# A change to a kernel

A Trainium2 kernel in raw Bass. Each change is traced through the code before it is run; then its result is given, and at the end why.

## The inputs

From the reference program:

~~~python
D_MODEL = 1024
BATCH = 1
SEQ = 512
DEPTH = 1
GRID_W = 64
Q_BLOCK = 128
ROPE_THETA = 10000.0
EPS = 1e-6
H_A = 8
QK_NOPE = 64
QK_ROPE = 32
V_DIM_A = 64
Q_LORA = 256
KV_LORA = 128
H_B = 8
KV_B = 2
HD_B = 64
D_FF = 4 * D_MODEL
PLE_DIM = 256
IN_SPLITS = [Q_LORA, KV_LORA + QK_ROPE, H_B * HD_B, KV_B * HD_B, KV_B * HD_B, D_MODEL, D_MODEL]
D_IN = sum(IN_SPLITS)
DEPTH_2 = 2
N_A_LAYERS = DEPTH_2 // 2
N_B_LAYERS = DEPTH_2 - N_A_LAYERS
GDN_HEADS = 8
GDN_DK = 128
GDN_DV = 128
GDN_QK_WIDTH = GDN_HEADS * GDN_DK
GDN_V_WIDTH = GDN_HEADS * GDN_DV
GDN_CONV = 4
GDN_CHUNK = 64
GDN_IN_WIDTH = 2 * GDN_QK_WIDTH + 2 * GDN_V_WIDTH + 2 * GDN_HEADS
FOX_HEADS = 16
FOX_HD = 64
FOX_WIDTH = FOX_HEADS * FOX_HD
FOX_QBLOCK = 128
KV_WIDTH = 2 * FOX_WIDTH + FOX_HEADS
D_FF_2 = int(math.ceil(8 * D_MODEL / 3 / 256) * 256)
RMS_EPS = 1e-6
_drawn_inputs = setup_inputs
def setup_inputs(seed=0):
    out = dict(first_inputs(seed))
    for name, value in second_inputs(seed + 1).items():
        if name != "x":
            out[name + "_2"] = value
    return out
def setup_inputs(seed=0):
    import zlib
    import numpy as np
    out = dict(_drawn_inputs(seed))
    spreads = {}
    factors = {'g_mix': 4.895, 'g_qa': 8.0, 'g_kva': 5.612, 'g_qn': 8.0, 'g_kn': 8.0, 'g_ple': 25.83}
    for name, (base, spread) in spreads.items():
        noise = np.random.default_rng([zlib.crc32(name.encode()), seed]).standard_normal(out[name].shape)
        drawn = base * np.exp(spread * noise) if base else spread * noise
        out[name] = __import__('jax').numpy.asarray(drawn.astype(out[name].dtype))
    for name, factor in factors.items():
        out[name] = (out[name] * factor).astype(out[name].dtype)
    return out
~~~

## The kernel

This version passes the check below. Parts that the changes do not touch are left out, as marked.

~~~python
import math
import numpy as np
P = 128
T = 512
TT = T // P
D = 1024
DT = D // P
EPS = 1e-6
GRID_W = 64
ROPE_THETA = 10000.0
HEADS = 8
NOPE, ROPE, DV_A = 64, 32, 64
# ... lines 13 to 27 left out
SOLVE = 32
# ... lines 29 to 88 left out
class Stage:
# ... lines 90 to 93 left out
    def sem(self, name):
        s = self.stack.enter_context(self.nc.semaphore(f"{self.label}_{name}"))
        self.sems.append(s)
        return s
# ... lines 98 to 117 left out
class Weights:
    def __init__(self, nc, enter, plan, packed):
# ... lines 120 to 124 left out
        self.high = enter(nc.sbuf_tensor("weights_high", [P, 2, CHUNK], f32r))
        self.low = enter(nc.sbuf_tensor("weights_low", [P, 2, CHUNK], f32r))
        self.loaded = [enter(nc.semaphore(f"weights_loaded_{s}")) for s in range(2)]
        self.high_ready = enter(nc.semaphore("weights_high_ready"))
# ... lines 129 to 302 left out
def build_program(nc, w, plan, constants, tables, out):
# ... lines 304 to 320 left out
    with ctx:
        weights = Weights(nc, enter, plan, w["weights"])
        const = enter(nc.sbuf_tensor("const", [P, N_SMALL_CONST], f32))
        gains = enter(nc.sbuf_tensor("gains", [P, N_GAINS], f32))
        conv = enter(nc.sbuf_tensor("conv", [P, N_CONV], f32))
        x = enter(nc.sbuf_tensor("x_stream", [P, DT, T], f32))
        square_sum = enter(nc.sbuf_tensor("square_sum", [P, T], f32))
        psum = enter(nc.psum_tensor("psum", [P, 8, T], f32))
# ... lines 329 to 332 left out
        def gain(name, tile=0):
            at = GAIN_AT[name] + tile
            return gains[:, at:at + 1]
        def product(bank, w_parts, a_parts, first, last):
            (wh, wl), (ah, al) = w_parts, a_parts
# ... lines 338 to 353 stand in the diff
            q_a, k_a = place("q_a", 64, [P, HEADS, T]), place("k_a", 80, [P, HEADS, T])
            v_a, qk_b, v_b = place("v_a", 96, [P, TT, HEADS * DV_A]), place("qk_b", 104, [P, 6, T]), place("v_b", 116, [P, TT, KV_B * HD_B])
            front(gates, split, q_a, k_a, v_a, qk_b, v_b)
            attention("attn", [LatentPair(n, q_a, k_a, v_a) for n in range(HEADS // 2)]
                      + [GroupedPair(n, qk_b, v_b) for n in range(HEADS // 2)], split, at=118)
        def front(gates, split, q_a, k_a, v_a, qk_b, v_b):
# ... lines 360 to 371 left out
            lower, upper = slice(0, HD_B), slice(HD_B, P)
# ... lines 373 to 379 left out
            with stage("front", 152) as s:
                entry = NextEntry(s, "mixer", lambda t: gain("g_mix", t), split, factor, 6, 7, squares)
                latent_stat, head_stat = s.sbuf("latent_stat", [P, 3, 2 * TT], f32), s.sbuf("head_stat", [P, 3, 6 * TT * 2], f32)
                const_in, gains_in, conv_in, table_in = [s.sem(n) for n in ("const_in", "gains_in", "conv_in", "table_in")]
                x_in = [s.sem(f"x_in_{n}") for n in range(4)]
                freed, k_read, tanh_ready = s.sem("freed"), s.sem("k_read"), s.sem("tanh_ready")
                values_turned, values_read = s.sem("values_turned"), s.sem("values_read")
                (latent_squared, latent_added, latent_summed, latent_mean, latent_root, latent_inverted, latent_spread,
                 latent_scaled, latent_high, latent_low) = [s.sem("latent_" + n) for n in (
                    "squared", "added", "summed", "mean", "root", "inverted", "spread", "scaled", "high", "low")]
                head_squared, head_summed, head_mean, head_root, head_inverted, head_spread, normed = [s.sem("head_" + n) for n in (
                    "squared", "summed", "mean", "root", "inverted", "spread", "normed")]
                swapped, scaled, turned_scaled, in_place = [s.sem(n) for n in ("swapped", "scaled", "turned_scaled", "in_place")]
# ... lines 393 to 399 left out
                with nc.Block() as block:
# ... lines 401 to 414 left out
                    def _(pe):
# ... lines 416 to 421 left out
                        def latent_sums():
                            for tile, source, ready in ((0, squares[:, 0, :], 1), (1, turned[:, 0, :], None)):
                                if ready is not None:
# ... lines 425 to 491 left out
                        for n in range(Q_TILES):
                            bank = free(first_q + n)
# ... lines 494 to 520 left out
                    def _(act):
# ... lines 522 to 541 left out
                        for n in range(3):
                            target = q_split[:, 0, n, :] if n < 2 else kv_split[:, 0, :]
                            act.wait_ge(latent_scaled, n + 1)
                            nc.scalar.copy(target, ring[n]).then_inc(latent_high, 1)
# ... lines 546 to 587 left out
                    def _(dve):
# ... lines 589 to 593 left out
                        def rope_tile(n):
                            tile, buffer, at, scale = jobs[n]
# ... lines 596 to 659 left out
                        for n in range(Q_TILES):
                            bank = (first_q + n) % 4
# ... lines 662 to 698 left out
        def attention(label, pairs, out_split, forget=False, prob=None, decayed=None, at=None):
# ... lines 700 to 702 left out
            with stage(label, at) as s:
# ... lines 704 to 706 left out
                (scored, max_ready, exp_ready, inverted, normed, turned, turned_act, attended, high_ready,
                 stored) = [s.sem(n) for n in (
                    "scored", "max_ready", "exp_ready", "inverted", "normed", "turned", "turned_act", "attended",
                    "high_ready", "stored")]
                if forget:
                    identity_16 = s.sbuf("identity_16", [P, P], bf16)
                    bias_16 = s.sbuf("bias_16", [P, P], bf16)
                    bias_ready = s.sem("bias_ready")
# ... lines 715 to 722 left out
                with nc.Block() as block:
# ... lines 724 to 818 left out
                    def _(act):
# ... lines 820 to 822 left out
                        def exponent(step):
# ... lines 824 to 827 left out
                            for head in range(2):
# ... lines 829 to 833 left out
                                nc.scalar.activation(prob_tiles[:, u % 6, 0:n], source, ACT.Exp, bias=small[:, 0, u:u + 1],
                                                     scale=-1.0 if forget else 1.0,
# ... lines 836 to 888 left out
        def whole_tile(chunk, m, bank, split):
            high, low = weights.parts(Chunk(chunk), DT)
            sl = slice(m * P, (m + 1) * P)
            for k in range(DT):
                last = product(psum[:, bank, :], (high[:, k, sl], low[:, k, sl]),
                               (split[:, 0, k, :], split[:, 1, k, :]), k == 0, k == DT - 1)
            last.then_inc(weights.products, 1)
        class NextEntry:
            def __init__(self, s, prefix, gain_at, split, factor, sum_bank, spread_bank, squares=None, root=True):
                self.gain_at, self.split, self.factor, self.squares, self.root_taken = gain_at, split, factor, squares, root
                self.sum_bank, self.spread_bank = sum_bank, spread_bank
                self.stat = s.sbuf(prefix + "_entry_stat", [P, 4, TT], f32)
# ... lines 901 to 910 stand in the diff
                                               in1=self.split[:, 0, k, :].bitcast(f32), op0=ALU.mult,
                                               op1=ALU.subtract).then_inc(self.low_done, 1)
            def square(self, act, k):
                ring = self.squares.shape[1]
                if k > ring:
                    act.wait_ge(self.accumulated, k - ring)
                target = square_sum[:] if k == 0 else self.squares[:, k % ring, :]
                nc.scalar.activation(target, x[:, k, :], ACT.Square).then_inc(self.squared, 1)
            def accumulate(self, dve, k):
                if k == 0:
                    return
                dve.wait_ge(self.squared, k + 1)
                if k >= 2:
# ... lines 924 to 930 stand in the diff
                        if not 0 <= k < DT or 2 * c >= len(banks):
                            continue
                        if k == 0:
                            pe.wait_ge(weights.low_ready, start + c + 1)
# ... lines 935 to 941 stand in the diff
                            last = product(psum[:, banks[2 * c + m], :], (high[:, k, sl], low[:, k, sl]),
                                           (self.split[:, 0, k, :], self.split[:, 1, k, :]), k == 0, k == DT - 1)
                            if k == DT - 1:
                                last.then_inc(weights.products, 1)
            def sum_squares(self, pe, accumulated=None):
                pe.wait_ge(self.accumulated if accumulated is None else accumulated, DT - 1)
# ... lines 948 to 951 left out
            def spread_factor(self, pe):
# ... lines 953 to 956 left out
                last.then_inc(self.spread, 1)
# ... lines 958 to 960 left out
            def copy_factor(self, act):
                act.wait_ge(self.spread, 1)
# ... lines 963 to 973 left out
        class Merge:
            def __init__(self, s, attended, gates, merged, part):
                self.attended, self.gates, self.merged, self.part, self.start = attended, gates, merged, part, weights.start["merge"]
                self.product_read, self.summed, self.high_ready, self.low_done = [
                    s.sem(f"merge_{n}") for n in ("product_read", "summed", "high_ready", "low_done")]
            def sync(self, sp):
                weights.load_for(sp, "merge")
            def tensor(self, pe):
                for i in range(2):
                    for c in range(2):
# ... lines 984 to 986 left out
                        for m in range(4):
                            if i == 1:
                                pe.wait_ge(self.product_read, 4 * c + m + 1)
                            sl = slice(m * P, (m + 1) * P)
                            for k in range(4):
                                a = 4 * c + k
                                last = product(psum[:, 4 * c + m, :], (high[:, k, sl], low[:, k, sl]),
                                               (self.attended[:, 0, a, :], self.attended[:, 1, a, :]), k == 0, k == 3)
                            last.then_inc(weights.products, 1)
            def scalar(self, act):
                weights.split_high(act, Chunk(self.start + 1))
                for i in range(2):
                    weights.split_high(act, Chunk(self.start + 2 * i + 2))
                    for m in range(4):
                        act.wait_ge(self.summed, 4 * i + m + 1)
                        nc.scalar.activation(self.merged[:, 0, 4 * i + m, :], self.part[:, 0, m, :], ACT.Copy,
                                             scale=0.5).then_inc(self.high_ready, 1)
                    weights.split_high(act, Chunk(self.start + 2 * i + 3))
            def vector(self, dve):
                def gate(i, c, m):
                    chunk = self.start + 2 * i + c
                    dve.wait_ge(weights.products, weights.tiles_before[chunk] + m + 1)
                    if i == 1:
                        dve.wait_ge(self.low_done if c == 0 else self.summed, m + 1)
                    nc.vector.scalar_tensor_tensor(out=self.part[:, c, m, :], in0=self.gates[:, DT * c + 4 * i + m, :], scalar=1.0,
                                                   in1=psum[:, 4 * c + m, :], op0=ALU.add, op1=ALU.mult).then_inc(self.product_read, 1)
                def low(i, m):
                    dve.wait_ge(self.high_ready, 4 * i + m + 1)
                    nc.vector.scalar_tensor_tensor(out=self.merged[:, 1, 4 * i + m, :], in0=self.part[:, 0, m, :], scalar=0.5,
                                                   in1=self.merged[:, 0, 4 * i + m, :].bitcast(f32),
                                                   op0=ALU.mult, op1=ALU.subtract).then_inc(self.low_done, 1)
# ... lines 1018 to 1031 left out
        class MixerOut:
            def __init__(self, s, merge, entry):
                self.merge, self.entry, self.start = merge, entry, weights.start["mixer_out"]
                self.added = s.sem("mixer_added")
            def sync(self, sp):
                weights.load_for(sp, "mixer_out")
            def tensor(self, pe):
# ... lines 1039 to 1045 left out
                for t in range(2, DT):
                    if t % 2 == 0:
                        pe.wait_ge(weights.low_ready, start + t // 2 + 1)
                    if t >= 4:
                        pe.wait_ge(self.added, t - 3)
                    whole_tile(start + t // 2, t % 2, t % 4, merged)
            def scalar(self, act):
                for t in range(DT):
                    act.wait_ge(self.added, t + 1)
# ... lines 1055 to 1058 left out
            def vector(self, dve):
# ... lines 1060 to 1062 left out
                for t in range(DT):
                    dve.wait_ge(weights.products, weights.tiles_before[self.start] + t + 1)
                    nc.vector.tensor_tensor(out=x[:, t, :], in0=psum[:, t % 4, :], in1=x[:, t, :], op=ALU.add).then_inc(self.added, 1)
# ... lines 1066 to 1071 left out
        class Mlp:
            half_tiles, half_chunks = 16, 8
            out_bank = (6, 7, 4, 5, 0, 1, 2, 3)
            def __init__(self, s, before, entry, following, embedding, hidden_high, hidden_low, rings):
# ... lines 1076 to 1079 left out
                self.rectified, self.squared, self.high_ready, self.hidden_ready, self.read, self.added = [s.sem(f"mlp_{n}") for n in (
# ... lines 1081 to 1091 left out
            def tensor(self, pe):
# ... lines 1093 to 1103 left out
                def down(half, c):
# ... lines 1105 to 1107 left out
                    for m in range(DT):
# ... lines 1109 to 1115 left out
                        sl = slice(m * P, (m + 1) * P)
# ... lines 1117 to 1121 left out
                pe.wait_ge(self.before.added, 6)
# ... lines 1123 to 1162 left out
            def vector(self, dve):
                def scale(half, m):
# ... lines 1165 to 1217 left out
            def high(self, act):
                act.wait_ge(self.p_in, 16)
                for t in range(2):
                    nc.scalar.copy(self.p_split[:, 0, t, :], self.p_tiles[:, t, :]).then_inc(self.high_ready, 1)
# ... lines 1222 to 1239 left out
        class PleGate:
# ... lines 1241 to 1249 left out
            def tensor(self, pe):
                bank = Mlp.out_bank
# ... lines 1252 to 1267 left out
            def scalar(self, act):
# ... lines 1269 to 1274 left out
                for t in range(DT + 1):
                    if t < DT:
# ... lines 1277 to 1279 left out
                        nc.scalar.activation(self.tanh[:, t % 2, :], self.pre[:, t % 2, :], ACT.Tanh, scale=0.5).then_inc(self.tanh_ready, 1)
                    if 1 <= t < DT:
                        act.wait_ge(self.added, t)
# ... lines 1283 to 1286 left out
                act.wait_ge(self.added, DT)
                self.following.square(act, DT - 1)
                self.following.first_high(act, DT - 1)
            def vector(self, dve):
# ... lines 1291 to 1294 left out
                for t in range(DT + 2):
# ... lines 1296 to 1303 left out
                    if 1 <= t <= DT:
                        dve.wait_ge(self.tanh_ready, t)
                        if t >= 3:
                            dve.wait_ge(self.added, t - 2)
# ... lines 1308 to 1311 left out
                        nc.vector.tensor_tensor(out=x[:, t - 1, :], in0=x[:, t - 1, :], in1=self.gated[:, (t - 1) % 2, :],
                                                op=ALU.add).then_inc(self.added, 1)
# ... lines 1314 to 1318 left out
        class FinalEntry:
            sum_bank, factor_bank, residual_bank = 6, 7, 6
            def __init__(self, s, first_split, split, scratch, residual_factor):
# ... lines 1322 to 1326 left out
                (self.gains_ready, self.first_high_done, self.first_low_done, self.squared, self.gain_squared, self.accumulated,
                 self.gain_accumulated, self.summed, self.steps, self.rooted, self.inverted, self.spread, self.factor_ready,
                 self.residual_spread, self.residual_ready, self.scaled, self.high_done, self.low_done) = [s.sem(f"final_{n}") for n in (
# ... lines 1330 to 1336 left out
            def first_high(self, act, t):
                if t == 0:
                    act.wait_ge(self.gains_ready, 1)
                nc.scalar.activation(self.first_split[:, 0, t, :], x[:, t, :], ACT.Copy,
                                     scale=self.gains[:, t:t + 1]).then_inc(self.first_high_done, 1)
# ... lines 1342 to 1348 left out
            def square(self, act, t):
# ... lines 1350 to 1353 left out
                nc.scalar.activation(self.gain_sum if t == 0 else self.gain_squares[:, t % 2, :], x[:, t, :], ACT.Square,
                                     scale=gain("g_final", t)).then_inc(self.gain_squared, 1)
# ... lines 1356 to 1395 left out
            def spread_factors(self, pe):
# ... lines 1397 to 1400 left out
                last.then_inc(self.spread, 1)
# ... lines 1402 to 1406 left out
            def copy_factor(self, act):
                act.wait_ge(self.spread, 1)
# ... lines 1409 to 1412 left out
            def high(self, act, t):
                act.wait_ge(self.scaled, t + 1)
                nc.scalar.copy(self.split[:, 0, t, :], self.ring[:, t % 4, :]).then_inc(self.high_done, 1)
            def operand(self, dve):
                dve.wait_ge(self.factor_ready, 1)
                for t in range(DT + 1):
                    if t < DT:
                        nc.vector.scalar_tensor_tensor(out=self.ring[:, t % 4, :], in0=x[:, t, :], scalar=self.gains[:, t:t + 1],
                                                       in1=self.factor, op0=ALU.mult, op1=ALU.mult).then_inc(self.scaled, 1)
                    if t >= 1:
                        dve.wait_ge(self.high_done, t)
                        nc.vector.tensor_tensor(out=self.split[:, 1, t - 1, :], in0=self.ring[:, (t - 1) % 4, :],
                                                in1=self.split[:, 0, t - 1, :].bitcast(f32), op=ALU.subtract).then_inc(self.low_done, 1)
# ... lines 1426 to 1430 left out
        class Closing:
            def __init__(self, s, prefix, gain_after, out_bank, last_tiles, ring, factor, following,
                         next_chunk, next_squares, floor=None):
                self.gain_after, self.out_bank, self.last_tiles, self.floor = gain_after, out_bank, last_tiles, floor
                self.entry, self.next_chunk, self.next_squares = following, next_chunk, next_squares
                self.squares, self.saved_tiles, self.scaled = ring[:, 0:2, :], ring[:, 2:4, :], ring[:, 4:8, :]
                self.factor = factor
                self.stat = s.sbuf(prefix + "_closing_stat", [P, 4, TT], f32)
                (self.squared, self.accumulated, self.saved, self.summed, self.mean, self.root, self.inverted) = [
                    s.sem(f"{prefix}_{n}") for n in (
# ... lines 1441 to 1446 stand in the diff
                pe.wait_ge(self.saved, 1)
                pe.wait_ge(self.accumulated, DT - 2)
                for j in range(TT):
                    last = nc.tensor.matmul(psum[:, self.out_bank[0], j:j + 1], square_sum[:, j * P:(j + 1) * P], ones, start=True, stop=True)
# ... lines 1451 to 1453 left out
                for j in range(TT):
                    last = nc.tensor.matmul(psum[:, self.out_bank[1], j:j + 1], self.squares[:, (DT - 1) % 2, j * P:(j + 1) * P], ones,
# ... lines 1456 to 1458 left out
                bank = self.out_bank[1]
                for j in range(TT):
                    last = nc.tensor.transpose(psum[:, bank, j * P:(j + 1) * P], self.stat[:, 2, j:j + 1].broadcast_to([P, P]),
                                            identity)
                last.then_inc(self.spread, 1)
            def load_roots(self, act):
                nc.scalar.activation(self.stat[:, 3, 0:1], ones, ACT.Sqrt)
            def square(self, act, m):
# ... lines 1467 to 1469 left out
                target = square_sum[:] if m == 0 else self.squares[:, m % 2, :]
                nc.scalar.activation(target, psum[:, self.out_bank[m], :], ACT.Square).then_inc(self.squared, 1)
                if m < 2:
                    nc.scalar.activation(self.saved_tiles[:, m, :], psum[:, self.out_bank[m], :], ACT.Copy,
                                         scale=self.gain_after(m)).then_inc(self.saved, 1)
# ... lines 1475 to 1485 stand in the diff
                dve.wait_ge(self.squared, m + 1)
                if m >= 2:
                    dve.wait_ge(self.accumulated, m - 1)
                nc.vector.tensor_tensor(out=square_sum[:], in0=square_sum[:], in1=self.squares[:, m % 2, :],
                                        op=ALU.add).then_inc(self.accumulated, 1)
            def factors(self, dve):
                stat = self.stat
                dve.wait_ge(self.part_summed, 1)
                part = psum[:, self.out_bank[0], 0:TT]
                if self.floor is None:
# ... lines 1496 to 1500 left out
                dve.wait_ge(self.summed, 1)
                nc.vector.scalar_tensor_tensor(out=stat[:, 0, :], in0=psum[:, self.out_bank[1], 0:TT], scalar=1.0 / D, in1=stat[:, 0, :],
                                               op0=ALU.mult, op1=ALU.add).then_inc(self.mean, 1)
                dve.wait_ge(self.root, 1)
# ... lines 1505 to 1515 stand in the diff
                                            op=ALU.mult).then_inc(self.scaled_ready, 1)
                    return
                nc.vector.scalar_tensor_tensor(out=target, in0=psum[:, self.out_bank[m], :], scalar=self.gain_after(m),
                                               in1=self.factor[:], op0=ALU.mult, op1=ALU.mult).then_inc(self.scaled_ready, 1)
            def add(self, dve, m, added):
                dve.wait_ge(self.scaled_ready, m + 1)
# ... lines 1522 to 1528 stand in the diff
                    self.add(dve, m, self.added)
                for m in (DT - 2, DT - 1):
                    self.entry.low(dve, m)
                for m in range(1, DT):
# ... lines 1533 to 1537 left out
        class TokenClosing:
            def __init__(self, s, banks, last_tiles, floor, turned_x, end_gain, results, junk):
                self.banks, self.last_tiles, self.floor = banks, last_tiles, floor
                self.turned_x, self.end_gain, self.results, self.junk = turned_x, end_gain, results, junk
                self.stat = s.sbuf("end_stat", [P, 5, 2 * TT], f32)
                (self.gain_in, self.x_turned, self.x_kept, self.squared, self.total, self.mean, self.rooted, self.inverted, self.scaled,
                 self.first_added, self.second_added, self.stored) = [s.sem("end_" + n) for n in (
                    "gain_in", "x_turned", "x_kept", "squared", "total", "mean", "rooted", "inverted", "scaled", "first_added",
# ... lines 1546 to 1566 left out
            def scalar(self, act):
# ... lines 1568 to 1570 left out
                for j in range(TT):
                    for half in range(2):
# ... lines 1573 to 1576 left out
                        nc.scalar.activation(self.junk[:, half, :], psum[:, self.banks[n], :], ACT.Square,
# ... lines 1578 to 1581 left out
            def gpsimd(self, pool):
                for j in range(TT):
                    pool.wait_ge(self.scaled, 2 * j + 1)
                    nc.gpsimd.tensor_tensor(out=self.results[:, 2 * j, :], in0=self.results[:, 2 * j, :], in1=self.turned_x[:, j, 0:T],
                                            op=ALU.add).then_inc(self.first_added, 1)
            def vector(self, dve):
                stat = self.stat
                def add(j):
                    dve.wait_ge(self.scaled, 2 * j + 2)
# ... lines 1591 to 1594 left out
                for j in range(TT):
# ... lines 1596 to 1606 left out
                    for half in range(2):
                        n = 2 * j + half
                        nc.vector.scalar_tensor_tensor(out=self.results[:, n, :], in0=psum[:, self.banks[n], :], scalar=stat[:, 3, j:j + 1],
                                                       in1=self.end_gain[:, half * T:(half + 1) * T], op0=ALU.mult,
                                                       op1=ALU.mult).then_inc(self.scaled, 1)
                add(TT - 1)
        class Projection:
# ... lines 1614 to 1618 left out
            def tensor(self, pe):
                start, split, before, out_bank = self.start, self.split, self.before, self.closing.out_bank
                def free(bank):
                    if before is not None:
                        before.wait_bank(pe, bank)
                    return bank
                pe.wait_ge(weights.low_ready, start + 1)
                high, low = weights.parts(Chunk(start), DT)
                for k in range(DT):
                    if before is not None:
                        before.wait_tile(pe, k)
                    for m in range(2):
                        sl = slice(m * P, (m + 1) * P)
                        last = product(psum[:, free(out_bank[m]) if k == 0 else out_bank[m], :], (high[:, k, sl], low[:, k, sl]),
# ... lines 1633 to 1635 left out
                for c in range(1, self.chunks):
                    pe.wait_ge(weights.low_ready, start + c + 1)
                    for m in range(2):
                        whole_tile(start + c, m, free(out_bank[2 * c + m]), split)
# ... lines 1640 to 1662 left out
        class GatedFeedForward:
            def __init__(self, s, label, entry, before, closing, hidden, ring):
# ... lines 1665 to 1668 left out
                (self.gate_ready, self.tanh_ready, self.gated_ready, self.inner_ready, self.high_ready, self.hidden_ready) = [
                    s.sem(f"{label}_{n}") for n in (
                        "gate_ready", "tanh_ready", "gated_ready", "inner_ready", "high_ready", "hidden_ready")]
            turns = (4, 6, 8, 10)
            @staticmethod
            def bank_of(f):
                return 2 * (f % 3)
            def sync(self, sp):
# ... lines 1677 to 1683 stand in the diff
                self.entry.spread_factor(pe)
                whole_tile(start + 2, 1, bank_of(2) + 1, split)
                for f in range(3, f_tiles):
                    pe.wait_ge(weights.low_ready, start + f + 1)
# ... lines 1688 to 1691 left out
                    if self.by_tokens and f in self.turns:
                        if f == 4:
                            pe.wait_ge(self.before.added, DT)
                            pe.wait_ge(self.entry.factor_ready, 1)
                        self.closing.turn_x(pe, self.turns.index(f))
                for c in range(self.down_chunks):
# ... lines 1698 to 1700 left out
                    for m in range(DT):
# ... lines 1702 to 1708 left out
                        for k in range(2):
                            first, end = c == k == 0, c == self.down_chunks - 1 and k == 1
                            if self.by_tokens:
                                j, half = m // 2, m % 2
                                token, sl = slice(j * P, (j + 1) * P), slice(half * T, (half + 1) * T)
                                last = product(psum[:, self.closing.banks[m], :], [hidden[:, n, 2 * c + k, token] for n in range(2)],
                                               (high[:, k, sl], low[:, k, sl]), first, end)
                            else:
                                sl = slice(m * P, (m + 1) * P)
                                last = product(psum[:, self.closing.out_bank[m], :], (high[:, k, sl], low[:, k, sl]),
# ... lines 1719 to 1722 left out
            def scalar(self, act):
# ... lines 1724 to 1728 left out
                for f in range(f_tiles):
# ... lines 1730 to 1732 left out
                    nc.scalar.activation(self.tanh[:, f % 2, :], self.gate[:, f % 2, :], ACT.Tanh, scale=0.5).then_inc(self.tanh_ready, 1)
# ... lines 1734 to 1747 left out
            def vector(self, dve):
# ... lines 1749 to 1756 left out
                for f in range(f_tiles):
                    bank = self.bank_of(f)
# ... lines 1759 to 1761 left out
                    nc.vector.tensor_tensor(out=self.gate[:, f % 2, :], in0=psum[:, bank, :], in1=entry.factor[:],
# ... lines 1763 to 1772 left out
                    nc.vector.scalar_tensor_tensor(out=self.inner[:, f % 2, :], in0=self.gated[:, f % 2, :], scalar=0.5,
                                                   in1=psum[:, bank + 1, :], op0=ALU.mult, op1=ALU.mult).then_inc(self.inner_ready, 1)
# ... lines 1775 to 1786 left out
        def copy_to(target, scale=None):
# ... lines 1788 to 1792 left out
        def gdn_project(ahead_of, split, qkv, z2, lower, columns, scratch, kept, spare, inverses):
# ... lines 1794 to 1812 left out
            with stage("gdn_in", 133) as s:
# ... lines 1814 to 1828 left out
                (bank_free, tap_done, convolved, tanh_ready, activated, z_read, squared, rows_summed, rows_logged, logs_turned, selector_ready, consts_in, col_dve, col_act, col_pe,
                 rows_written, diff_ready, diff_exp, kk_done, lower_ready, solver_in, made, taken, eye_in, rows_at) = [s.sem(n) for n in (
# ... lines 1831 to 1833 left out
                grown_in = [s.sem(f"grown_in_{n}") for n in range(2)]
                blocks_out, written, zeroed = s.sem("blocks_out"), s.sem("written"), s.sem("zeroed")
                ba_ready, ba_turned, first_scaled = s.sem("ba_ready"), s.sem("ba_turned"), s.sem("first_scaled")
# ... lines 1837 to 1848 left out
                with nc.Block() as block:
# ... lines 1850 to 2006 left out
                    def _(act):
# ... lines 2008 to 2020 left out
                        for o in range(n_tiles):
# ... lines 2022 to 2027 left out
                            nc.scalar.activation(mixed[:, o % 2, :], psum[:, bank_of(o), :], ACT.Copy,
                                                 scale=conv[:, tile + 3 * n_tiles:tile + 3 * n_tiles + 1]).then_inc(tap_done, 1)
# ... lines 2030 to 2225 left out
        class GdnChain:
            def __init__(self, s, qkv, z2, lower, columns, kept, spare, inverses, split):
# ... lines 2228 to 2254 left out
                def bank(job):
# ... lines 2256 to 2263 left out
                def tensor(pe):
# ... lines 2265 to 2359 left out
                    def outputs(n):
                        for half in range(2):
# ... lines 2362 to 2366 left out
                            for i, h in enumerate(half_heads[half]):
                                target = psum[:, b, i * P:(i + 1) * P]
# ... lines 2369 to 2507 left out
                def vector(dve):
# ... lines 2509 to 2537 left out
                    def level5(n):
                        for p, name in ((0, "u5"), (0, "t5"), (1, "u5")):
# ... lines 2540 to 2543 left out
                            target = inverse_t[rows, n, :, z:z + SOLVE] if name == "u5" else inverse[rows, n, :, 0:SOLVE]
                            nc.vector.tensor_scalar(target, source, -1.0, None, ALU.mult).then_inc(u5_ready, 1)
# ... lines 2546 to 2608 left out
                    def last_gate(half):
                        n = TT - 1
                        at = slice(n * GH + 4 * half, n * GH + 4 * half + 4)
# ... lines 2612 to 2614 left out
                        for i, h in enumerate(half_heads[half]):
# ... lines 2616 to 2620 left out
                    def lows(n, halves_of=(0, 1)):
                        for half in halves_of:
                            at = slice(4 * half, 4 * half + 4)
# ... lines 2624 to 2668 left out
        class ForgetIn:
            def __init__(self, s, entry, before, query_gain, query_split, keys, queries, values, minus_c, minus_c_in, rows):
# ... lines 2671 to 2676 left out
                (self.query_high, self.query_low, self.evicted, self.values_read, self.bias_in, self.gated, self.step,
                 self.exp_ready, self.ln_ready, self.written) = [s.sem(n) for n in (
                    "query_high", "query_low", "evicted", "values_read", "bias_in", "gated", "step", "exp_ready", "ln_ready", "written")]
                self.banks = (6, 7, 2, 3, 5, 0)
# ... lines 2681 to 2689 left out
            def value_done(self, side, j):
                return weights.tiles_before[self.start + self.first_value + 2 * side + 1] + j + 1
            def sync(self, sp):
                sp.dma_start(self.bias[:], w["b_forget_2"].rearrange("(h a) -> h a", a=1)).then_inc(self.bias_in, 16)
# ... lines 2694 to 2700 stand in the diff
                at = 256 - FOX_HEADS - 64
                for k in range(DT):
                    last = product(psum[0:64 + FOX_HEADS, self.forget_bank, :], [y[:, k, at:at + 64 + FOX_HEADS] for y in parts],
                                   (split[:, 0, k, :], split[:, 1, k, :]), k == 0, k == DT - 1)
                last.then_inc(weights.products, 1)
                self.entry.spread_factor(pe)
                for o in range(4, 2 * DT):
# ... lines 2708 to 2713 left out
                    whole_tile(self.chunk_of(o), o % 2, self.banks[o % 6], split if o < DT else self.query_split)
# ... lines 2715 to 2732 left out
            def scalar(self, act):
                start, entry = self.start, self.entry
                weights.split_high(act, Chunk(start + 2))
                for k in range(DT):
                    nc.scalar.activation(self.query_split[:, 0, k, :], x[:, k, :], ACT.Copy,
                                         scale=self.query_gain(k)).then_inc(self.query_high, 1)
# ... lines 2739 to 2743 left out
                nc.scalar.activation(self.e, self.size, ACT.Exp, scale=-1.0).then_inc(self.exp_ready, 1)
# ... lines 2745 to 2755 left out
                for side in range(2):
                    weights.split_high(act, Chunk(start + self.first_value + 2 * side + 2))
                    for j in range(TT):
                        act.wait_ge(weights.products, self.value_done(side, j))
                        nc.scalar.activation(self.values[:, j, side * T:(side + 1) * T], psum[:, self.value_banks[j], :], ACT.Copy,
                                             scale=entry.stat[:, 2, j:j + 1]).then_inc(self.values_read, 1)
                    if side == 0:
                        weights.split_high(act, Chunk(start + self.first_value + 3))
            def vector(self, dve):
# ... lines 2765 to 2775 left out
                def evict(o):
                    dve.wait_ge(weights.products, self.tile_done(o))
                    source = psum[:, self.banks[o % 6], :]
# ... lines 2779 to 2809 left out
        gates, split = place("gates", 0, [P, 2 * DT, T]), place("split", 32, [P, 2, DT, T], f32r)
# ... lines 2811 to 2820 left out
        columns, scratch = place("gdn_kept_columns", 120, [P, 8, TT * GH]), place("gdn_scratch", 121, [P, 6, T])
# ... lines 2822 to 2878 left out
        def projection(s, label, layer, entry, operand, before=None):
# ... lines 2880 to 2883 left out
        def feed_forward(s, layer, entry, before, following=None, next_chunk=None, next_squares=None):
            label = f"ffn{layer}"
            banks, last_tiles = (6, 7, 2, 3, 4, 5, 0, 1), weights.tiles_before[weights.end(label) - 1]
# ... lines 2887 to 2991 left out
~~~

## The check

Each version is built for the chip and then run in the instruction-level simulator with its race detector on. The run must end, and the outputs must be finite and agree with the reference within bounds. A version can fail by a data race, a semaphore race, a deadlock, NaN or inf, wrong values, a read of memory that it has not written, or a refusal by the build. The simulator fills memory that was never written with NaN and refuses most reads of bytes that still belong to an earlier tile. The race detector takes semaphore waits and drains, with what follows from them, as order. Queue order serves between TensorE's matmuls and transposes, except in the row-tile case below; on another engine it does not order a compute instruction's write after an earlier compute instruction's read, whatever the distance. It also counts as data races, when nothing orders them, two engines on one PSUM bank and 32-partition quadrant, reads included; two matmuls from different row tiles of one tiling mode into one bank and quadrant; and two Pool instructions in which different Q7 cores both read or both write the same 16 partitions, the cores being counted from each operand's start partition. A wait on an engine's compute instruction covers its earlier compute instructions. Most reads of SBUF or PSUM bytes last written under another tensor's name are refused, padding included.

## Change 1, to the kernel above

~~~diff
--- before.py
+++ after.py
@@ -338,16 +338,27 @@
             nc.tensor.matmul(bank, wh, ah, start=first, stop=False)
             nc.tensor.matmul(bank, wh, al, start=False, stop=False)
             return nc.tensor.matmul(bank, wl, ah, start=False, stop=last)
-        def product_by_parts(pe, k, banks, w_parts, x_parts, high_done, low_done):
+        token_halves = (slice(0, T // 2), slice(T // 2, T))
+        def product_by_parts(pe, k, banks, w_parts, x_parts, high_done, low_done, half_done=None):
             (wh, wl), (xh, xl) = w_parts, x_parts
             columns = [(bank, slice(m * P, (m + 1) * P)) for m, bank in enumerate(banks)]
-            pe.wait_ge(high_done, k + 1)
-            for bank, sl in columns:
+            if k == 0 and half_done is not None:
+                for side, tokens in enumerate(token_halves):
+                    pe.wait_ge((half_done, high_done)[side], 1)
+                    for bank, sl in columns:
+                        nc.tensor.matmul(psum[:, bank, tokens], wh[:, k, sl], xh[:, tokens], start=side == 0, stop=False,
+                                         skip_group_check=True)
+                        nc.tensor.matmul(psum[:, bank, tokens], wl[:, k, sl], xh[:, tokens], start=False, stop=False,
+                                         skip_group_check=True)
+            else:
+                pe.wait_ge(high_done, k + 1)
+            for bank, sl in columns if k or half_done is None else ():
                 nc.tensor.matmul(psum[:, bank, :], wh[:, k, sl], xh, start=k == 0, stop=False)
                 nc.tensor.matmul(psum[:, bank, :], wl[:, k, sl], xh, start=False, stop=False)
             pe.wait_ge(low_done, k + 1)
             for bank, sl in columns:
-                last = nc.tensor.matmul(psum[:, bank, :], wh[:, k, sl], xl, start=False, stop=k == DT - 1)
+                last = nc.tensor.matmul(psum[:, bank, :], wh[:, k, sl], xl, start=False, stop=k == DT - 1,
+                                        skip_group_check=half_done is not None)
                 if k == DT - 1:
                     last.then_inc(weights.products, 1)
         def block_one(gates, split):
@@ -901,10 +912,15 @@
                 (self.high_done, self.low_done, self.summed, self.mean, self.rooted, self.inverted, self.spread,
                  self.factor_ready) = [s.sem(f"{prefix}_entry_{n}") for n in (
                     "high_done", "low_done", "summed", "mean", "rooted", "inverted", "spread", "factor_ready")]
+                self.half_done = s.sem(f"{prefix}_entry_half_done")
                 if squares is not None:
                     self.squared, self.accumulated = s.sem(prefix + "_entry_squared"), s.sem(prefix + "_entry_accumulated")
             def high(self, act, k):
                 nc.scalar.activation(self.split[:, 0, k, :], x[:, k, :], ACT.Copy, scale=self.gain_at(k)).then_inc(self.high_done, 1)
+            def first_high(self, act, side):
+                tokens = token_halves[side]
+                nc.scalar.activation(self.split[:, 0, 0, tokens], x[:, 0, tokens], ACT.Copy,
+                                     scale=self.gain_at(0)).then_inc((self.half_done, self.high_done)[side], 1)
             def low(self, dve, k):
                 dve.wait_ge(self.high_done, k + 1)
                 nc.vector.scalar_tensor_tensor(out=self.split[:, 1, k, :], in0=x[:, k, :], scalar=self.gain_at(k),
@@ -924,7 +940,7 @@
                     dve.wait_ge(self.accumulated, k - 1)
                 nc.vector.tensor_tensor(out=square_sum[:], in0=square_sum[:], in1=self.squares[:, k % self.squares.shape[1], :],
                                         op=ALU.add).then_inc(self.accumulated, 1)
-            def first_chunks(self, pe, start, banks):
+            def first_chunks(self, pe, start, banks, by_halves=False):
                 lag = 1 if start + 1 in weights.apart else 4
                 for i in range(DT + lag):
                     for c, k in ((0, i), (1, i - lag)):
@@ -935,7 +951,7 @@
                         high, low = weights.parts(Chunk(start + c), DT)
                         if c == 0:
                             product_by_parts(pe, k, banks[0:2], (high, low), (self.split[:, 0, k, :], self.split[:, 1, k, :]),
-                                             self.high_done, self.low_done)
+                                             self.high_done, self.low_done, self.half_done if by_halves else None)
                             continue
                         for m in range(2):
                             sl = slice(m * P, (m + 1) * P)
@@ -1441,6 +1457,7 @@
                         "squared", "accumulated", "saved", "result_summed", "result_mean", "result_root", "result_inverted")]
                 (self.spread, self.factor_copied, self.scaled_ready) = [
                     s.sem(f"{prefix}_{n}") for n in ("result_spread", "factor_copied", "scaled_ready")]
+                self.half_scaled, self.half_added = s.sem(f"{prefix}_half_scaled"), s.sem(f"{prefix}_half_added")
                 self.added, self.next_squared, self.next_summed, self.part_summed, self.part_mean = [
                     s.sem(f"{prefix}_{n}") for n in ("added", "next_squared", "next_summed", "part_summed", "part_mean")]
             def tensor(self, pe):
@@ -1475,11 +1492,16 @@
             def scalar(self, act):
                 act.wait_ge(self.mean, 1)
                 nc.scalar.activation(self.stat[:, 1, :], self.stat[:, 0, :], ACT.Sqrt).then_inc(self.root, 1)
+                act.wait_ge(self.half_added, 1)
+                self.entry.first_high(act, 0)
                 act.wait_ge(self.scaled_ready, 1)
                 nc.scalar.copy(self.factor[:], psum[:, self.out_bank[1], :]).then_inc(self.factor_copied, 1)
                 for m in range(DT):
                     act.wait_ge(self.added, m + 1)
-                    self.entry.high(act, m)
+                    if m == 0:
+                        self.entry.first_high(act, 1)
+                    else:
+                        self.entry.high(act, m)
                     target = square_sum[:] if m == 0 else self.next_squares[:, m, :]
                     nc.scalar.activation(target, x[:, m, :], ACT.Square).then_inc(self.next_squared, 1)
             def accumulate(self, dve, m):
@@ -1505,11 +1527,6 @@
                 nc.vector.reciprocal(stat[:, 2, :], stat[:, 1, :]).then_inc(self.inverted, 1)
             def scale(self, dve, m):
                 target = self.scaled[:, m % 4, :]
-                if m == 0:
-                    dve.wait_ge(self.spread, 1)
-                    nc.vector.tensor_tensor(out=target, in0=self.saved_tiles[:, m, :], in1=psum[:, self.out_bank[1], :],
-                                            op=ALU.mult).then_inc(self.scaled_ready, 1)
-                    return
                 if m == 1:
                     dve.wait_ge(self.factor_copied, 1)
                     nc.vector.tensor_tensor(out=target, in0=self.saved_tiles[:, m, :], in1=self.factor[:],
@@ -1522,7 +1539,15 @@
                 nc.vector.tensor_tensor(out=x[:, m, :], in0=x[:, m, :], in1=self.scaled[:, m % 4, :], op=ALU.add).then_inc(added, 1)
             def vector(self, dve):
                 self.factors(dve)
-                for m in range(DT):
+                dve.wait_ge(self.spread, 1)
+                for side, tokens in enumerate(token_halves):
+                    nc.vector.tensor_tensor(out=self.scaled[:, 0, tokens], in0=self.saved_tiles[:, 0, tokens],
+                                            in1=psum[:, self.out_bank[1], tokens],
+                                            op=ALU.mult).then_inc((self.half_scaled, self.scaled_ready)[side], 1)
+                    dve.wait_ge((self.half_scaled, self.scaled_ready)[side], 1)
+                    nc.vector.tensor_tensor(out=x[:, 0, tokens], in0=x[:, 0, tokens], in1=self.scaled[:, 0, tokens],
+                                            op=ALU.add).then_inc((self.half_added, self.added)[side], 1)
+                for m in range(1, DT):
                     self.scale(dve, m)
                     if m >= 2:
                         self.entry.low(dve, m - 2)
@@ -1677,7 +1702,7 @@
                 weights.load_for(sp, self.label)
             def tensor(self, pe):
                 start, f_tiles, split, bank_of, hidden = self.start, self.f_tiles, self.entry.split, self.bank_of, self.hidden
-                self.entry.first_chunks(pe, start, (0, 1, 2, 3))
+                self.entry.first_chunks(pe, start, (0, 1, 2, 3), True)
                 self.entry.sum_squares(pe, self.before.next_summed)
                 pe.wait_ge(weights.low_ready, start + 3)
                 whole_tile(start + 2, 0, bank_of(2), split)
@@ -2694,7 +2719,7 @@
                 weights.load_for(sp, "fox_in")
             def tensor(self, pe):
                 start, split = self.start, self.entry.split
-                self.entry.first_chunks(pe, start, self.banks[0:4])
+                self.entry.first_chunks(pe, start, self.banks[0:4], True)
                 self.entry.sum_squares(pe, self.before.next_summed)
                 pe.wait_ge(weights.low_ready, start + 3)
                 parts = weights.parts(Chunk(start + 2), DT)
~~~

### Trace

**Step 1. The hunks in order.**
- `product_by_parts`: a `half_done` argument is added. At k=0 the high part is multiplied in two 256-token halves, into `psum[:, bank, tokens]`. `token_halves` is new.
- `NextEntry.__init__`: new semaphore `half_done`. New `first_high(act, side)` writes `split[:, 0, 0, tokens]`.
- `first_chunks`: a `by_halves` flag, passed to the c=0 chunk on `banks[0:2]`.
- `Closing.__init__`: new semaphores `half_scaled` and `half_added`.
- `Closing.scalar`: waits `half_added`, does `first_high(0)`, and only then copies the factor out of `psum[:, out_bank[1], :]`. Tile 0's second half follows after `added` 1.
- `Closing.scale` loses its m=0 branch. `Closing.vector` does tile 0 in two halves, then runs m=1..7.
- `GatedFeedForward.tensor` passes True with banks (0, 1, 2, 3). `ForgetIn.tensor` passes True with `self.banks[0:4]`.

**Step 2. Do the PSUM written-bits come out right at k=0?** For each bank, side 0 issues wh with `start=True` on columns 0..255, then wl with start False. The PSUM page of the Trainium skill says that a first matmul clears the bits of the whole 2 KiB bank on the quadrants it writes. Side 1's wh, start False, on columns 256..511 therefore finds clear bits and overwrites. Side 1's wl adds. The xl product then covers all 512 columns, all with bits set, and adds. For k=1..7 every matmul has start False. The sums equal the old ones.

The k≥1 high products carry no `skip_group_check`, while the xl ones do. What the builder makes of that mixture is not printed, so no verdict rests on it.

**Step 3. Operands.** `xh[:, tokens]` is [128, 256] f32r in SBUF. Each output is 256 fp32 columns inside one bank. ScalarE reads and writes SBUF at byte offsets 0 and 1024 of a tile. VectorE takes one PSUM input and one SBUF input. All are legal. No SBUF is added.

**Step 4. VectorE's own dependencies.** Side 0: the multiply writes `scaled[:, 0, 0:256]` and raises `half_scaled`, which is waited for at 1, and the add raises `half_added`. Side 1: `scaled_ready` goes to 1 and is waited for, and the add takes `added` to 1. Later, `scale(1)` takes `scaled_ready` to 2, and `add(1)` waits for 2. The totals for m=1..7 are unchanged. Tile 4 reuses `scaled[:, 0]`: before it, `low(1)` at m=3 waits `high_done` 2, which ScalarE gives after `added` 2, so both half adds are covered.

**Step 5. Can it deadlock?** ScalarE waits `half_added`, and VectorE reaches it after `spread` without needing anything from ScalarE beyond the root. ScalarE then waits `scaled_ready` 1, which VectorE gives without ScalarE. `factor_copied` follows, and `scale(1)` proceeds. PE waits `half_done` 1, `high_done` 1, then `low_done` 1, and each has a producer. No cycle appears.

**Step 6. SBUF overlap of x and split.** ScalarE reads `x[:, 0, 0:256]` after `half_added` while VectorE adds into `x[:, 0, 256:512]`. The bytes are disjoint. PE reads `split` columns 0..255 while ScalarE writes 256..511, also disjoint. VectorE's `low(0)` waits `high_done` 1, which covers the earlier half as well. Older PE reads of `split` precede the `spread` transposes, and `half_added` comes after those.

**Step 7. What did the old wait also protect?** Formerly PE's first matmul waited `high_done` 1. ScalarE's order was: wait `scaled_ready` 1, copy the factor from `out_bank[1]`, wait `added` 1, `high(0)`. So `high_done` 1 implied that VectorE's read and ScalarE's factor copy of `out_bank[1]` were both over. Now `half_done` 1 comes from `first_high(act, 0)`, which is issued before `nc.scalar.copy(self.factor[:], psum[:, self.out_bank[1], :])`. It also implies only VectorE's side 0 add, not its side 1 multiply, which reads `psum[:, self.out_bank[1], 256:512]`. Does PE write that bank at k=0?

**Step 8. The banks in `fox_in`.** `self.banks = (6, 7, 2, 3, 5, 0)`, so `banks[0:2]` is (6, 7). `self.before` has `next_summed`, an attribute that `Closing` defines. `feed_forward` gives `banks, last_tiles = (6, 7, 2, 3, 4, 5, 0, 1), ...`. The line building its closing is left out, but with this tuple `out_bank[1]` is 7. PE's sequence after `half_done` 1 is:
- bank 6, columns 0..255: wh with start True, then wl.
- bank 7, columns 0..255: wh with start True, then wl.

The spread factor still sits in bank 7. VectorE's side 1 multiply reads bank 7 columns 256..511, and ScalarE's copy reads bank 7 columns 0..511. PE has no wait on `scaled_ready` or `factor_copied` before side 1's `high_done`.

**Step 9. Is there another wait in between?** `first_chunks` at c=0, k=0 has only `pe.wait_ge(weights.low_ready, start + c + 1)`. That counts weight splits on VectorE. The printed VectorE sequence from `dve.wait_ge(self.spread, 1)` to the last `entry.low` contains no weight split, so one placed before it orders nothing here. The places where the next chunk's split could stand are left out. A split after the whole closing would make PE late for all of it and leave nothing for the halves to gain. No printed line orders PE behind the factor copy.

**Step 10. How likely is the overlap?** After `first_high(0)`, ScalarE's next work is the factor copy, 512 elements from PSUM. PE gets `half_done` at the same moment and reaches bank 7 after two 256-column matmuls. The copy is then running or not yet done. PE writes the very columns it reads, so this is a data conflict as well as a bank conflict. The PSUM page says that two engines on one bank and quadrant at once collide even at disjoint columns, so the halves separate nothing. A stale-factor mixup could give wrong values too, but the detector sees the unordered pair first.

**Step 11. The feed-forward site.** Its banks are (0, 1, 2, 3), and the preceding projection's `out_bank` is left out. If its second bank is 0 or 1, the same fault occurs there. It stays open.

**Step 12. Weighing.** The arithmetic, counts and SBUF accesses hold. The early start removes the order between PE's first write of the factor's bank and the two readers of that bank. Forecast: a data race on PSUM bank 7, PE's k=0 matmul against ScalarE's factor copy and VectorE's side 1 multiply. What remains uncertain is the left-out construction of the closing and the group check.

Verdict before the run: it fails with a data race (chance of passing: 10 in 100).

### Result

The version failed with a data race.

~~~text
PsumBankConflict: PSUM bank conflict (core 0): PE WRITE(psum) and the earlier DVE READ(psum) both use PSUM bank 1, partitions 0-31, and nothing orders them: the earlier instruction is DVE instruction #1037 and engine PE is only synchronized with DVE instructions through #1036.
Prior Instruction I-12708 : DVE TensorTensor out=[dt.float32@ring2_set+2304:[[4096, 128], [1, 256]]] in=[dt.float32@ring2_set+1280:[[4096, 128], [1, 256]], dt.float32@psum_set+768:[[4096, 128], [1, 256]]] op=AluOpType.mult  update:S[mixed_gdn_out_scaled_ready]++1
Current Instruction I-9325 :  PE Matmult out=[dt.float32@psum_set+512:[[4096, 128], [1, 256]]] in=[dt.float32r@split_set:[[8192, 128], [1, 256]], dt.float32r@weights_high_set+2176:[[4096, 128], [1, 128]]] start_tensor_calc=True stop_tensor_calc=False tile_size=(128, 128) tile_position=(0, 0) 
~~~

## Trying a fix

Steps 7 to 11 found it: PE's bank 1 matmul against DVE #1037, the side 1 multiply, is step 11's open site. Before `banks[1]` PE must wait `high_done` 1, which follows that multiply and the factor copy; `product_by_parts` also serves `fox_in`.

~~~diff
--- before.py
+++ after.py
@@ -347,4 +347,6 @@
                     pe.wait_ge((half_done, high_done)[side], 1)
                     for bank, sl in columns:
+                        if bank != banks[0]:
+                            pe.wait_ge(high_done, 1)
                         nc.tensor.matmul(psum[:, bank, tokens], wh[:, k, sl], xh[:, tokens], start=side == 0, stop=False,
                                          skip_group_check=True)
~~~

`high_done` 1 comes from `first_high(act, 1)`, after `added` 1 and the factor copy, so both readers of the factor bank precede PE's write there. `banks[0]` still starts on `half_done`; its part-sum reads precede `half_added`. The new wait needs nothing from PE, so no cycle appears. Written-bits stay as traced. Left are the mixed `skip_group_check` flags and the left-out lines; a pass is likely. Chance of passing: 84 in 100.

The patched version stopped with an error in the simulator.

~~~text
RuntimeError: I-9338: start=False matmul into psum outside an open accumulation group in that PSUM bank (none started, already stopped, or the data belongs to another group): missing start=True?
~~~

### A second try, on top of the first

The bank conflict no longer shows, and a group fault that it hid does. Counting one number per wait and matmul from I-9325, now the wait before bank 1, makes I-9338 likely the first `wh` product at k=1. It is start=False without `skip_group_check`, while every k=0 matmul of its bank, the opening `start=side == 0` included, carries that flag. The message says no group is open for it, so the flagged start likely registers none. Step 2 had left this mixture open. The change's flags set it off. A repair can make one declared group per bank, from side 0's start to the stop at k=7. Removing the flags does so and keeps the check; flagging k=1 to 7 as well would switch it off.

~~~diff
--- before.py
+++ after.py
@@ -349,8 +349,6 @@
                         if bank != banks[0]:
                             pe.wait_ge(high_done, 1)
-                        nc.tensor.matmul(psum[:, bank, tokens], wh[:, k, sl], xh[:, tokens], start=side == 0, stop=False,
-                                         skip_group_check=True)
-                        nc.tensor.matmul(psum[:, bank, tokens], wl[:, k, sl], xh[:, tokens], start=False, stop=False,
-                                         skip_group_check=True)
+                        nc.tensor.matmul(psum[:, bank, tokens], wh[:, k, sl], xh[:, tokens], start=side == 0, stop=False)
+                        nc.tensor.matmul(psum[:, bank, tokens], wl[:, k, sl], xh[:, tokens], start=False, stop=False)
             else:
                 pe.wait_ge(high_done, k + 1)
@@ -360,6 +358,5 @@
             pe.wait_ge(low_done, k + 1)
             for bank, sl in columns:
-                last = nc.tensor.matmul(psum[:, bank, :], wh[:, k, sl], xl, start=False, stop=k == DT - 1,
-                                        skip_group_check=half_done is not None)
+                last = nc.tensor.matmul(psum[:, bank, :], wh[:, k, sl], xl, start=False, stop=k == DT - 1)
                 if k == DT - 1:
                     last.then_inc(weights.products, 1)
~~~

Each bank now has one registered start, on columns 0..255, and one stop, so the k=1 product finds a group open. The start clears the whole bank's bits, so side 1 overwrites and later products add; values and waits are unchanged. The risk is side 1: if the check ties a group to the started columns rather than the bank, its start=False is refused. The message speaks of the bank, which favours a pass only moderately. Chance of passing: 55 in 100.

The patched version passed the check.

The pass bears out both repairs together: the wait in front of `banks[1]` and the removal of the flags. Neither was run alone to a pass, and the patched version was not run on a chip. Together they cure the fault, but side 0 in `banks[1]` no longer starts before `high_done` 1. The first try's "PE must wait `high_done` 1" is too strong: `factor_copied` 1 stands behind `scaled_ready` 1 and the copy, so a wait on it would cover both readers too; that was not run. By the printed lines the second try changes only `skip_group_check` and no wait, operand, start or stop: it lets the simulator's group check follow the same matmuls, and mends no fault that a chip would meet. The numbering of I-9338, which counts waits as instructions, stays inferred. `fox_in` goes through the same lines.

## Why change 1 failed

The rule is the check's and the PSUM page's: two engines may not use one bank and quadrant at once, even at disjoint columns. Before the change, PE's wait on `high_done` 1 stood behind `scaled_ready`, the factor copy and `added` 1, and so kept PE off the factor's bank until both readers were done.

The PSUM page says such overlap raises `PSUM_COLLISION` and spoils reads, so a chip could give wrong values wherever the two accesses overlap in time. PE can also overwrite columns the copy has yet to read. No chip timing was run.

The second fault's rule is the simulator's: a start=False matmul that is checked needs an accumulation group open in its bank. The runs fit a start under `skip_group_check` opening none for it. With the flags gone, the narrow start serves the later, wider matmuls in that bank.

The trace in hindsight. Step 7 decided it: `half_done` 1 covers only the side 0 add and precedes the factor copy. The reported VectorE read is the side 1 multiply that it names.

Step 12's "a data race on PSUM bank 7" is false of the reported pair, which is on bank 1 at the feed-forward entry; whether bank 7 races too stays unsettled.

Step 11 left that site open because the preceding `out_bank` is not printed; the result settles that the second bank of the closing named in the report is 1. Step 8's bank 7 in `fox_in` rests on the left-out closing, and step 9 on left-out weight splits; neither the `fox_in` site nor the ScalarE pair was reported. At both sites the patched version puts PE's first write of `banks[1]` behind `high_done` 1, which follows the multiply and the copy. Step 6's claim about older `split` reads also rests on unseen order.

Step 2 was right to leave the mixed `skip_group_check` open: the build accepted it, but the simulator stopped on a group error once the race was gone. Its sums agree with the pass.

To carry over. When a wait is replaced by an earlier half-tile signal, list every read and write the old wait also covered, and check each PSUM bank and SBUF range touched after the new one. Splitting columns within a bank separates no engines. Where a start=False matmul is under the group check, leave the start that opens its group under it too; the runs do not show what the flag does on a group's other matmuls.
